# A change to a kernel

A Trainium2 kernel in raw Bass. Each change is traced through the code before it is run; then its result is given, and at the end why.

## The inputs

From the reference program:

~~~python
D_MODEL = 1024
BATCH = 1
SEQ = 512
DEPTH = 2
D_MIX = D_MODEL
W_CONV = D_MIX // 4
W_GLA = D_MIX // 4
W_MLA = D_MIX // 4
W_CFM = D_MIX // 4
SC_WIDTH = 3
GLA_HEADS = 4
GLA_DV = W_GLA // GLA_HEADS
GLA_DK = GLA_DV // 2
GLA_LOWRANK = 16
GLA_TAU = 16.0
GLA_CHUNK = 64
MLA_HEADS = 4
MLA_V_DIM = W_MLA // MLA_HEADS
MLA_NOPE = 64
MLA_ROPE = 32
MLA_Q_RANK = 256
MLA_KV_RANK = 128
ROPE_BASE = 10000.0
Q_BLOCK = 128
CFM_WIDTH = 31
D_FF = 2816
FFN_CONV_WIDTH = 3
DN_ALPHA = (2.0 * DEPTH) ** 0.25
DN_BETA = (8.0 * DEPTH) ** -0.25
EPS = 1e-5
SPLIT_SIZES = (
    W_CONV, W_CONV, W_CONV,
    GLA_HEADS * GLA_DK, GLA_HEADS * GLA_DK, W_GLA, W_GLA,
    GLA_LOWRANK, GLA_LOWRANK,
    MLA_Q_RANK, MLA_KV_RANK, MLA_ROPE,
    2 * W_CFM,
)
D_IN = sum(SPLIT_SIZES)
CHUNK = 64
N_MEM = 256
ROPE_THETA = 10000.0
LN_EPS = 1e-5
POOL_GROUPS = 4
POOL_GROUP_DIM = 128
POOL_WINDOWS = (2, 4, 8, 16)
POOL_WIDTH = POOL_GROUPS * POOL_GROUP_DIM
ATT_HEADS = 8
ATT_HEAD_DIM = 64
def setup_inputs(seed=0):
    out = dict(first_inputs(seed))
    for name, value in second_inputs(seed + 1).items():
        if name != "x":
            out[name + "_2"] = value
    return out
def setup_inputs(seed=0):
    import zlib
    import numpy as np
    out = dict(_drawn_inputs(seed))
    spreads = {}
    factors = {'b_gla_a': 5.862,
     'g_gla_head': 10.802,
     'g_mla_q': 5.06,
     'g_cfm_ln': 16.157,
     'b_cfm_ln': 11.242,
     'b_in_2': 6.198,
     'pool_scale_2': 8.989}
    for name, (base, spread) in spreads.items():
        noise = np.random.default_rng([zlib.crc32(name.encode()), seed]).standard_normal(out[name].shape)
        drawn = base * np.exp(spread * noise) if base else spread * noise
        out[name] = __import__('jax').numpy.asarray(drawn.astype(out[name].dtype))
    for name, factor in factors.items():
        out[name] = (out[name] * factor).astype(out[name].dtype)
    return out
~~~

## The kernel

This version passes the check below. Parts that the changes do not touch are left out, as marked.

~~~python
from contextlib import ExitStack
import concourse.bass as bass
from concourse import mybir
P = 128
S = 512
NT = S // P
D = 1024
KC = D // P
L = 2
F32 = mybir.dt.float32
F32R = mybir.dt.float32r
I32 = mybir.dt.int32
# ... lines 13 to 16 left out
ADD, SUB, MUL, MAX, MIN = ALU.add, ALU.subtract, ALU.mult, ALU.max, ALU.min
# ... lines 18 to 27 left out
MH, NOPE, ROPE, MD = 4, 64, 32, 96
R0 = NOPE
MLA_SCALE = MD ** -0.5
NE, NG = 16, 4
# ... lines 32 to 35 left out
K_ID, K_SWA, K_SWB, K_TRF, K_TRB, K_HEAD, K_BLK, K_FREQ, K_CNT, K_REV, K_TOK, K_BNO, K_END = (
# ... lines 37 to 40 left out
def shape_constants():
# ... lines 42 to 47 left out
    c[i ^ 32, K_SWB + i] = 1.0
# ... lines 49 to 68 left out
COUNTS = {
# ... lines 70 to 73 left out
    "h_st": (0, 0, 4),
# ... lines 75 to 95 left out
    "ga_mm": (0, 2, 0),
    "kd_tr": (0, 2, 0),
    "gla_scores": (0, 8, 0),
# ... lines 99 to 105 stand in the diff
    "at_tr": (0, 16, 32),
    "at_out": (0, 16, 32),
    "tok_tr": (0, 4, 4),
    "tile_sum": (0, 6, 3),
    "mem_tr": (0, 0, 4),
    "iw_tr": (0, 0, 1),
    "ix_s": (0, 0, 24),
    "m_s": (0, 0, 16),
# ... lines 114 to 122 stand in the diff
    "tab_sin": (1, 0, 0),
    "par_ld": (0, 13, 9),
    "proj_ev": (0, 16, 21),
# ... lines 126 to 151 left out
    "gt_sig": (0, 0, 25),
    "mg_hi": (0, 0, 8),
    "rb_ld": (0, 0, 4),
    "rt_sc": (0, 0, 1),
# ... lines 156 to 159 left out
    "gt_use": (0, 0, 26),
# ... lines 161 to 175 left out
    "head_rope": (0, 5, 13),
# ... lines 177 to 197 left out
    "mg_lo": (0, 0, 8),
    "rt_oh": (0, 0, 1),
    "be_ok": (0, 0, 1),
    "slot_oh": (0, 0, 1),
    "rt_dest": (0, 0, 1),
# ... lines 203 to 219 left out
    def __init__(self, name, sem, step=1):
        self.name, self.sem, self.step = name, sem, step
# ... lines 222 to 224 left out
    def at(self, lane, k):
        layer_is = self.counts[lane.block]
        if lane.block == 2 and self.paced:
            layer_is -= self.paced * TURN_MAX
            k = lane.past * self.paced + k
        return lane.layer * (layer_is * self.step) + (self.first[lane.block] + k) * self.step
    def up(self, lane):
        lane.raised[self] = lane.raised.get(self, 0) + 1
        return self.step
    def last(self, lane, back=0):
        k = lane.raised[self] - back
        if lane.turn is not None:
            k = lane.turn[1] * TURNS.get(lane.turn[0], {}).get(self.name, 0) + k
        return self.at(lane, k)
class Lane:
    def __init__(self, eng, began):
        self.eng, self.began = eng, began
# ... lines 242 to 261 left out
    def alone(self, value):
        value = self.eng.to_reg(value) if self.block else value
        self.eng.wait_ge(self.began, 1)
        return value
class Stream:
# ... lines 267 to 303 left out
    def load(self, sp, j, parts, turn=0, size=RAW):
        assert len(parts) == 2
        sp.eng.wait_ge(self.split, sp.alone(self.number(sp, j, turn, size) + 1))
        for dst, src in parts:
            sp.eng.dma_start(dst, src).then_inc(self.loaded[j % RAW], 16)
# ... lines 309 to 337 left out
class Feed:
# ... lines 339 to 356 left out
    def load(self, sp, n, src):
# ... lines 358 to 361 left out
        sp.eng.dma_start(dst, src).then_inc(self.loaded[n % self.RAW // 2], 16)
# ... lines 363 to 384 left out
def flat(ap):
    return ap.rearrange("p a b -> p (a b)")
def over(ap, shape):
    return ap.broadcast_to(shape)
def build(nc, t, out):
    ctx = ExitStack()
    with ctx:
# ... lines 392 to 395 left out
        def signal(name, step=1):
            return Signal(name, sem(name), step)
# ... lines 398 to 402 left out
        konst = sb("konst", [P, K_END])
        gb = sb("gb", [P, 2, D])
        cosA, sinA = sb("cosA", [P, S]), sb("sinA", [P, S])
        cosB, sinB = sb("cosB", [P, S]), sb("sinB", [P, S])
# ... lines 407 to 410 left out
        ones = sb("ones", [P, P])
# ... lines 412 to 418 left out
        ident = konst[:, K_ID:K_ID + P]
        bank = [ctx.enter_context(nc.psum_tensor(f"bank{i}", [P, S], F32)) for i in range(8)]
# ... lines 421 to 465 left out
        spare = flat(glu[:])[:, 0:NT * W]
# ... lines 467 to 471 left out
        ld, ld_x = signal("ld_start", 16), signal("ld_x", 16)
        v_step, a_step = signal("v_step"), signal("a_step")
        set_up = signal("set_up")
        tab_arg, tab_sin, tab_mm, tab_ev = signal("tab_arg"), signal("tab_sin"), signal("tab_mm"), signal("tab_ev")
        gb_ld = signal("gb_ld", 16)
        norm_var, norm_sd, norm_z = signal("norm_var"), signal("norm_sd"), signal("norm_z")
        tile_sum = signal("tile_sum")
        norm_tr, norm_hi, norm_lo = signal("norm_tr"), signal("norm_hi"), signal("norm_lo")
        par_ld = signal("par_ld", 16)
        par_tr, par_col = signal("par_tr"), signal("par_col")
        proj_ev = signal("proj_ev")
        ga_mm, la_part, la_x, gexp = signal("ga_mm"), signal("la_part"), signal("la_x"), signal("gexp")
        gv_ev = signal("gv_ev")
        rms_in, rms_sq, rms_mm, rms_rs = signal("rms_in"), signal("rms_sq"), signal("rms_mm"), signal("rms_rs")
        y_val, y_hi, y_lo = signal("y_val"), signal("y_hi"), signal("y_lo")
        cfm_mm, cfm_ln, c_done = signal("cfm_mm"), signal("cfm_ln"), signal("cfm_conv")
        kd_val, kd_tr, kd_ev = signal("kd_val"), signal("kd_tr"), signal("kd_ev")
        g_q, g_s, g_m, g_o, g_st, g_state, g_oev = (signal(n) for n in (
            "gla_q", "gla_scores", "gla_masked", "gla_out", "gla_kv", "gla_state", "gla_out_read"))
        tok_ms, tok_sd, tok_y, tok_tr, tok_hi, tok_lo = (signal(n) for n in (
            "tok_ms", "tok_sd", "tok_y", "tok_tr", "tok_hi", "tok_lo"))
        c_val, c_h, c_l = signal("c_val"), signal("c_h"), signal("c_l")
        head_ev, head_sw, head_rope, k_cp, v_ev = (signal(n) for n in (
# ... lines 495 to 502 left out
        def norm_v(V, n, last_unit, summed=None):
# ... lines 504 to 518 left out
            def variance(i):
                V.eng.wait_ge(v_step.sem, V.alone(v_step.last(V)))
                V.eng.bn_aggr(mv[:, i, :], flat(stats[:, i, :, :])).then_inc(norm_var.sem, norm_var.up(V))
# ... lines 522 to 572 left out
        def norm_a(A, n, held=True, rows_scaled=None):
# ... lines 574 to 634 left out
        def chunk(T, units, j, out_bank, cols=slice(0, P), turn=0, size=RAW, kc=KC, n=S, src=None, between=None):
# ... lines 636 to 664 left out
        GA, KR, CQ, CKV = SLOT[12], SLOT[12], SLOT[13], SLOT[15]
# ... lines 666 to 723 left out
        def rows_products(T, tile, first, count, held, x_hi, x_lo, late=None, order=None, ready=None):
# ... lines 725 to 781 left out
        def tensor1(T):
            pe = T.eng
            begun_units(T, LAST, 0)
            def projected(k):
# ... lines 786 to 791 left out
                elif k >= 14:
                    T.eng.wait_ge(proj_ev.sem, proj_ev.at(T, k))
                elif k >= 2:
                    T.eng.wait_ge(proj_ev.sem, proj_ev.at(T, k if k == 8 else k - 1))
# ... lines 796 to 807 left out
            def values(j):
                wh, wl = ring.weights(T, U_GV + j)
                if j == 0:
                    T.eng.wait_ge(v_ev.sem, v_ev.at(T, 2))
                    T.eng.wait_ge(head_rope.sem, head_rope.at(T, 5))
# ... lines 813 to 824 left out
            def dense_work():
                for what, k, _ in BEGUN:
# ... lines 827 to 830 left out
                    elif what == "mean":
                        T.eng.wait_ge(proj_ev.sem, proj_ev.at(T, 13))
# ... lines 833 to 848 left out
            def gla_scores(n):
# ... lines 850 to 855 left out
                pe.matmul(bank[B_GS][:], eqk[:, d, 1, c * P:c * P + P], flat(qbd[:]), start=True, stop=True).then_inc(g_s.sem, g_s.up(T))
# ... lines 857 to 878 left out
            T.eng.wait_ge(proj_ev.sem, proj_ev.at(T, 4))
# ... lines 880 to 892 left out
            def swap(r):
                if r >= 2:
                    T.eng.wait_ge(head_rope.sem, head_rope.at(T, r - 1))
                src = qh[0:MD, r, :] if r < MH else proj[0:MD, KR, :]
                pe.matmul(bank[4 + r % 2][0:MD, :], konst[0:MD, K_SWA:K_SWA + MD], src, start=True, stop=True).then_inc(head_sw.sem, head_sw.up(T))
# ... lines 898 to 909 left out
            T.eng.wait_ge(proj_ev.sem, proj_ev.at(T, 7))
# ... lines 911 to 954 left out
            T.eng.wait_ge(proj_ev.sem, proj_ev.at(T, 16))
# ... lines 956 to 980 left out
        def squares_a(A, srcs):
            for i, src in enumerate(srcs):
                A.eng.activation(sq[:, i, :], src, ACT.Square).then_inc(rms_sq.sem, rms_sq.up(A))
        def rstd_a(A, r, b, scale=1.0):
# ... lines 985 to 990 left out
        def gain_a(A, first, dst, src):
            for i in range(2):
                A.eng.wait_ge(y_val.sem, y_val.at(A, first + i + 1))
                A.eng.activation(xT_hi[:, dst + i, :], src[i], ACT.Copy, scale=col(G_BR + dst + i)).then_inc(y_hi.sem, y_hi.up(A))
# ... lines 995 to 1001 left out
        def scalar1(A):
# ... lines 1003 to 1021 left out
            def evicted(k):
                unit_done(U_OF[k])
                c = ORDER[k]
                act.activation(proj[:, SLOT[c], :], bank[CHUNK_BANK[k]][:], ACT.Sigmoid if c in (1, 3) else ACT.Copy).then_inc(proj_ev.sem, proj_ev.up(A))
# ... lines 1026 to 1031 left out
            A.eng.wait_ge(proj_ev.sem, proj_ev.last(A))
# ... lines 1033 to 1064 left out
            A.eng.wait_ge(head_rope.sem, head_rope.at(A, 5))
# ... lines 1066 to 1089 left out
            for n in range(17):
                if n:
# ... lines 1092 to 1094 left out
                    act.activation(flat(pT[(n - 1) % 2][:]), bank[B_TR][:], ACT.Copy).then_inc(at_te.sem, at_te.up(A))
# ... lines 1096 to 1155 left out
        def tap_of(i, s, tap):
            first = W_UP + 22 * (s % 2) + s // 2 + tap * 44
            return flat(pcol[:, first:].rearrange("p (n a) -> p n a", a=1)[:, bass.ds(i * 2, 1), :])
        def gain_v(V, first, dst, src):
            for i in range(2):
                V.eng.wait_ge(y_hi.sem, y_hi.at(V, first + i + 1))
                V.eng.scalar_tensor_tensor(xT_lo[:, dst + i, :], src[i], col(G_BR + dst + i),
                                                  xT_hi[:, dst + i, :].bitcast(F32), MUL, SUB).then_inc(y_lo.sem, y_lo.up(V))
        def tok_ms_v(V, w, src):
            V.eng.tensor_tensor(spare, flat(src[:]), flat(src[:]), MUL).then_inc(v_step.sem, v_step.up(V))
# ... lines 1166 to 1168 left out
        def tok_y_v(V, k, src):
# ... lines 1170 to 1172 left out
            V.eng.tensor_tensor(src[:], src[:], over(gst[:, 32:36].unsqueeze(2), [P, NT, W]), MUL).then_inc(tok_y.sem, tok_y.up(V))
# ... lines 1174 to 1179 left out
        def vector1(V):
# ... lines 1181 to 1188 left out
            def short_conv(i):
                c, hh, b = (proj[:, SLOT[x + i], :] for x in (6, 8, 4))
                V.eng.wait_ge(proj_ev.sem, proj_ev.at(V, POS[4 + i] + 1))
# ... lines 1192 to 1202 left out
            def conformer(count):
                for _ in range(min(count, len(taps))):
                    tap, i = taps.pop(0)
                    w = col(W_CF + 2 * tap + i)
                    if tap == 0:
                        V.eng.wait_ge(proj_ev.sem, proj_ev.at(V, POS[2 * i + 1] + 1))
# ... lines 1209 to 1229 left out
            for hh in range(MH + 1):
                r = qh[R0:MD, hh, :] if hh < MH else proj[R0:MD, KR, :]
                o = r if hh < MH else kh[R0:MD, 0, :]
                V.eng.wait_ge(head_sw.sem, head_sw.at(V, hh + 1))
                v.tensor_tensor(turn, bank[4 + hh % 2][R0:MD, :], sinA[R0:MD, :], MUL).then_inc(v_step.sem, v_step.up(V))
                v.tensor_tensor(r, r, cosA[R0:MD, :], MUL).then_inc(v_step.sem, v_step.up(V))
                V.eng.wait_ge(v_step.sem, v_step.last(V))
                v.tensor_tensor(o, r, turn, ADD).then_inc(head_rope.sem, head_rope.up(V))
                V.eng.wait_ge(head_rope.sem, head_rope.last(V))
            V.eng.wait_ge(la_part.sem, la_part.at(V, 4))
            for d in range(2):
                v.scalar_tensor_tensor(lax[:, d, :], lax[:, d, :], 0.0, qikd[:, d, 0, :], MIN, SUB).then_inc(v_step.sem, v_step.up(V))
                V.eng.wait_ge(v_step.sem, v_step.last(V))
                for c in range(NT):
                    cs = slice(c * P, c * P + P)
                    v.tensor_tensor_scan(eqk[:, d, 0, cs], ones[:], lax[:, d, cs], 0.0, MUL, ADD).then_inc(v_step.sem, v_step.up(V))
# ... lines 1246 to 1276 left out
            head = konst[:, K_HEAD:K_HEAD + GH].unsqueeze(2)
# ... lines 1278 to 1280 left out
            def gla_read(n):
# ... lines 1282 to 1291 left out
                elif n == 3:
                    v.memset(state[:], 0.0).then_inc(g_state.sem, g_state.up(V))
                    V.eng.wait_ge(g_state.sem, g_state.last(V))
            def gla_mask(n):
                d = n // 4
                if n % 4 != 3:
                    V.eng.wait_ge(g_st.sem, g_st.at(V, n + 1 if n < 4 else n))
                    v.tensor_tensor(stnew[:], bank[B_GKV][:, 0:W], konst[:, K_BLK:K_BLK + W], MUL).then_inc(v_step.sem, v_step.up(V))
                    V.eng.wait_ge(v_step.sem, v_step.last(V))
                V.eng.wait_ge(g_s.sem, g_s.at(V, n + 1))
                tri = konst[:, K_TRF + P * d:K_TRF + P * d + P].unsqueeze(1)
# ... lines 1303 to 1305 left out
            def gla_heads():
                og16 = flat(og[:]).rearrange("p (g n) -> p g n", n=GVD)
# ... lines 1308 to 1397 left out
        ROPED, POOL0, MQ_0 = 13, 13, 17
# ... lines 1399 to 1409 left out
        qk = s5("qk", [P, 8, S])
        vv = s5("vv", [P, NT, S])
        iq = s5("iq", [P, 4, S])
# ... lines 1413 to 1418 left out
        up = s5("up", [P, 4, S])
# ... lines 1420 to 1444 left out
        feed = Feed(sem, [wt[:, i, :] for i in range(Feed.RAW)],
                    *([w[:, i, :] for i in range(2)] + [flat(x[:, 4 + 2 * i:6 + 2 * i, :]) for i in range(2)]
# ... lines 1447 to 1454 left out
        oh = s7("oh", [P, 3, NT, NE])
# ... lines 1456 to 1469 left out
        work = [flat(mk[:, x:x + 2, :]) for x in (0, 2)]
        prow_b = vv[:, 0, 0:P]
        v_bias = mvv[:, 0, :]
        iwT = mvv[0:AH, 1, :]
        rel = [up[:, x, :] for x in range(2)]
# ... lines 1475 to 1481 stand in the diff
        h_dram = nc.dram_tensor("h_rows", (S, D), F32).ap()
        mem_tr, mem_hi, mem_lo, iw_fm, iw_tr, iw_ev, mk_ev, mv_ev, pool_hi, pool_lo = (signal(n) for n in (
            "mem_tr", "mem_hi", "mem_lo", "iw_fm", "iw_tr", "iw_ev", "mk_ev", "mv_ev", "pool_hi", "pool_lo"))
# ... lines 1485 to 1497 stand in the diff
        OUT2_HOMES = [flat(x[:, c:c + 2, :]) for x, c in ((d_lo, 0), (d_lo, 2), (bm_lo, 0), (bm_lo, 2), (b_lo, 0), (b_lo, 2), (b_hi, 8), (b_hi, 10))]
        ring.hold(2, U2_OUT + 4, [U2_OUT - 1] * 4, OUT2_HOMES)
        def loads2(E):
# ... lines 1501 to 1505 left out
            def pairs(j0, src, c0):
                for j in range(4):
                    dst = ring.raw[(j0 + j) % RAW][:, :].rearrange("p (k n) -> p k n", k=2)
                    ring.load(E, j0 + j, [(dst[:, k:k + 1, :], src[:, 2 * j + k:2 * j + k + 1, c0:c0 + S]) for k in range(2)])
# ... lines 1510 to 1535 left out
            def expert_load(n):
                w, e, k = Feed.UNITS[n]
                if w < 2:
                    src = t[("w1_2", "w3_2")[w]][bass.ds(l, 1), e, :, :].rearrange("o (p k) n -> (o p) k n", p=P)[:, 2 * k:2 * k + 2, :]
                else:
                    src = t["w2_2"][bass.ds(l, 1), e, :, :].rearrange("o (k p) n -> (o p) k n", p=P)[:, k, :]
                feed.load(E, n, src)
            E.eng.wait_ge(mg_lo.sem, E.alone(mg_lo.at(E, KC)))
# ... lines 1544 to 1547 left out
            for i in range(NT):
                E.eng.wait_ge(norm_z.sem, E.alone(norm_z.at(E, i + 1)))
                sp.dma_start(h_dram[i * P:i * P + P, :], h[:, i, :]).then_inc(h_st.sem, h_st.up(E))
            for n in range(Feed.RAW, len(Feed.UNITS)):
                expert_load(n)
            E.eng.wait_ge(be_ok.sem, E.alone(be_ok.at(E, 1)))
# ... lines 1554 to 1556 left out
            with sp.Fori(0, NOV) as bb:
                E.loop("sp_moe", bb)
                with E.eng.If(bb < E.turns):
# ... lines 1560 to 1563 left out
                    for i in range(6):
                        if i < 4:
                            src = (w1, w3)[i // 2][bass.ds(le, 1), :, 4 * (i % 2):4 * (i % 2) + 4, :].rearrange("o p k n -> (o p) k n")
                            dst = wt[:, 2 * i:2 * i + 2, :].rearrange("p a (k n) -> p (a k) n", n=S)
                        else:
                            src = w2[bass.ds(le, 1), :, 2 * (i % 2):2 * (i % 2) + 2, :].rearrange("o p k n -> (o p) k n")
                            dst = wt[:, 2 * i:2 * i + 2, :]
                        sp.dma_start(dst, src).then_inc(ov_wt.sem, ov_wt.up(E))
                E.loop_end(NOV)
        def splits2(G):
# ... lines 1574 to 1584 left out
            G.eng.wait_ge(rt_dest.sem, G.alone(rt_dest.at(G, 1)))
            G.eng.wait_ge(h_st.sem, G.alone(h_st.at(G, 4)))
# ... lines 1587 to 1602 left out
            G.eng.wait_ge(be_ok.sem, G.alone(be_ok.at(G, 1)))
# ... lines 1604 to 1639 left out
        def tensor2(T):
            pe = T.eng
            begun_units(T, LAST, 0)
            def vectors_turned():
                T.eng.wait_ge(par_ld.sem, T.alone(par_ld.at(T, PAR2)))
# ... lines 1645 to 1651 stand in the diff
                        for m in range(2):
# ... lines 1653 to 1664 stand in the diff
                i, c = 1 + n // AH, n % AH // 2
                if n == 0:
                    T.eng.wait_ge(head_rope.sem, head_rope.at(T, 5))
# ... lines 1668 to 1670 left out
                for x, r in enumerate((slice(0, 64), slice(64, P))):
                    pe.matmul(bank[IX_BANK[x]][:, 0:(i + 1) * P], iq[r, c, i * P:i * P + P], ikd[r, 0:(i + 1) * P],
                              start=True, stop=True).then_inc(ix_s.sem, ix_s.up(T))
            for c in range(5):
                if c == 2:
                    vectors_turned()
                if c >= 3:
# ... lines 1678 to 1685 stand in the diff
            last.then_inc(ring.done, 1)
# ... lines 1687 to 1702 stand in the diff
                    for i in range(NT):
                        last = pe.transpose(bank[7][:, AH * i:AH * i + AH], iwT[:, i * P:i * P + P], ident[0:AH, 0:AH])
                    last.then_inc(iw_tr.sem, iw_tr.up(T))
            for c in range(5, 21):
                if c < 8:
                    T.eng.wait_ge(gv_ev.sem, gv_ev.at(T, c - 4))
                else:
                    T.eng.wait_ge(proj_ev.sem, proj_ev.at(T, c - 2))
# ... lines 1711 to 1718 stand in the diff
            for j in range(4):
                if j >= 2:
                    T.eng.wait_ge(mk_ev.sem, mk_ev.at(T, j - 1))
                chunk(T, ring, U2_MK + j, bank[4 + j % 2], n=NM, src=tuple([m[:, k, :] for k in range(KC)] for m in (memT_hi, memT_lo)))
            wh, wl = (w[:, 0:S].rearrange("p (g e) -> p g e", g=4) for w in ring.weights(T, U2_PW))
            T.eng.wait_ge(proj_ev.sem, proj_ev.at(T, 21))
# ... lines 1725 to 1735 left out
            def gate_and_branch(f):
# ... lines 1737 to 1741 left out
                if f > 16:
                    T.eng.wait_ge(gt_use.sem, gt_use.at(T, f - 1))
                elif f:
                    T.eng.wait_ge(gt_sig.sem, gt_sig.at(T, f))
                yield from passes(u, KC, [xT_hi[:, k, :] for k in range(KC)], [xT_lo[:, k, :] for k in range(KC)], bank[gate][:])
                if 0 < f <= 16:
                    T.eng.wait_ge(gt_use.sem, gt_use.at(T, f))
# ... lines 1749 to 1799 left out
            for i in range(NT):
                fill(M_PIECES[18 + i])
                T.eng.wait_ge(m_or.sem, m_or.at(T, min(i + 3, 4)))
                if i >= 2:
                    T.eng.wait_ge(tok_lo.sem, tok_lo.at(T, i - 1))
                for c in range(4):
# ... lines 1806 to 1811 stand in the diff
                    nk = (i + 1) * P
                    if u:
                        T.eng.wait_ge(a_sc.sem, a_sc.at(T, 2 * u))
                    for x, r in enumerate((slice(0, 64), slice(64, P))):
                        last = pe.matmul(bank[2 + x][:, 0:nk], qk[r, n, i * P:i * P + P], qk[r, 4 + n, 0:nk], start=True, stop=True)
# ... lines 1817 to 1844 left out
            rows_products(T, 0, U2_OUT, KC, len(OUT2_HOMES) // 2, mT_hi, mT_lo, late=lambda: T.eng.wait_ge(gt_use.sem, gt_use.at(T, 24)),
                          ready=lambda k: T.eng.wait_ge(mg_lo.sem, mg_lo.at(T, k + 1)))
# ... lines 1847 to 1852 left out
                if half == 0:
                    turned_rows(T, NT - 1)
            last.then_inc(ring.done, 1)
# ... lines 1856 to 1869 stand in the diff
                    for k in range(4):
                        last = pe.transpose(bank[y][:, k * P:k * P + P], src[:, 4 * y + k, :], ident)
                    yield last
# ... lines 1873 to 1929 left out
            T.eng.wait_ge(be_ok.sem, T.alone(be_ok.at(T, 1)))
            T.pace(pace)
            with pe.Fori(0, NOV) as bb:
                T.loop("t_moe", bb)
                with T.eng.If(bb < T.turns):
# ... lines 1935 to 1939 left out
                    for w in range(2):
                        for k in range(KC):
                            src = wt[:, 4 * w + k // 2, (k % 2) * S:(k % 2) * S + S]
                            last = pe.matmul(bank[2 + w][:], ov_xT[:, k, :], src, start=k == 0, stop=k == KC - 1)
# ... lines 1944 to 1956 left out
        def gt_sig_done(lane):
            return lane.raised.get(gt_sig, 0)
        def gt_use_done(lane):
            return lane.raised.get(gt_use, 0)
        def scalar2(A):
# ... lines 1962 to 1974 left out
            for m in range(2):
                act.dma_start(memrow[:, m, :], mem[:, m, :]).then_inc(rb_ld.sem, rb_ld.up(A))
            A.eng.wait_ge(par_col.sem, par_col.at(A, 1))
            pdest = [ikd[:]] + [iq[:, c, :] for c in range(4)] + [qk[:, 4 + c, :] for c in range(4)] + [qk[:, c, :] for c in range(4)] \
# ... lines 1979 to 1987 left out
            for c in range(21):
                if 5 <= c < SCORED:
                    for _ in range(12 if c == 5 else 4):
                        relu()
                A.eng.wait_ge(ring.done, ring.products(A, V_CH[c]))
# ... lines 1993 to 1998 stand in the diff
                if c >= 19:
                    if c == 19:
                        A.eng.wait_ge(ring.hi_made, A.alone(ring.hi_is(A, U2_MK - 1)))
                    ring.high(A, U2_MK + c - 19)
                if c == ROPED + 2:
# ... lines 2004 to 2024 left out
            def sigmoids(upto):
                for _ in range(upto - gt_sig_done(A)):
# ... lines 2027 to 2029 left out
                    if f >= 2:
                        A.eng.wait_ge(gt_use.sem, gt_use.at(A, f - 1))
                    act.activation(sg[f % 2][:], bank[gate_banks(f)[0]][:], ACT.Sigmoid, bias=col(B_GT + 8 * n + d)).then_inc(gt_sig.sem, gt_sig.up(A))
# ... lines 2033 to 2053 left out
            for u in range(NT * PAIRS + 3):
# ... lines 2055 to 2062 left out
                if 0 < u <= NT * PAIRS:
                    for k in (2 * u - 2, 2 * u - 1):
# ... lines 2065 to 2068 left out
                        act.activation(flat(apT[k % 2])[:, 0:nk], bank[4 + k % 2][:, 0:nk], ACT.Copy).then_inc(at_te.sem, at_te.up(A))
# ... lines 2070 to 2080 left out
            for k in range(KC):
                A.eng.wait_ge(gt_use.sem, gt_use.at(A, 17 + k if k < 2 else 24))
                act.activation(mT_hi[k], merged[k], ACT.Copy).then_inc(mg_hi.sem, mg_hi.up(A))
# ... lines 2084 to 2087 left out
            act.dma_start(rbias[:], over(t["router_bias_2"].rearrange("(o n) -> o n", o=1), [P, NE])).then_inc(rb_ld.sem, rb_ld.up(A))
            act.dma_start(row128[:], t["konst"][:, K_END:K_END + P]).then_inc(rb_ld.sem, rb_ld.up(A))
            A.eng.wait_ge(ring.done, ring.products(A, U2_R))
            act.activation(scT[:], bank[0][0:NE, :], ACT.Sigmoid).then_inc(rt_sc.sem, rt_sc.up(A))
# ... lines 2092 to 2095 left out
            def hidden_high(e):
                A.eng.wait_ge(h_tr.sem, h_tr.at(A, e + 1))
                act.activation(flat(hT_hi[:]), bank[4][:], ACT.Copy).then_inc(h_hi.sem, h_hi.up(A))
# ... lines 2099 to 2124 left out
            A.eng.wait_ge(be_ok.sem, A.alone(be_ok.at(A, 1)))
            A.pace(pace)
            with act.Fori(0, NOV) as bb:
                A.loop("a_moe", bb)
                with A.eng.If(bb < A.turns):
# ... lines 2130 to 2135 left out
                    act.activation(flat(ov_hT[:]), bank[4][:], ACT.Copy).then_inc(ov_read.sem, ov_read.up(A))
# ... lines 2137 to 2141 left out
            for ended in (x_hi, act_h, h_hi, y_ev, gt_sig):
                act.nop().then_inc(ended.sem, ended.up(A))
        def vector2(V):
# ... lines 2145 to 2148 left out
            def memory_low():
                for b in range(4):
                    V.eng.wait_ge(mem_hi.sem, mem_hi.at(V, b + 1))
                    v.tensor_tensor(memT_lo[:, 2 * b:2 * b + 2, :], bank[4 + b][:].rearrange("p (k m) -> p k m", k=2),
# ... lines 2153 to 2163 stand in the diff
                w, x = 2 << g4, up[:, g4, :]
                V.eng.wait_ge(proj_ev.sem, proj_ev.at(V, POOL0 + g4 + 1))
                cur, sh, k = x, 1, 0
                while sh < w:
                    nxt = work[k % 2]
# ... lines 2169 to 2174 left out
                v.tensor_tensor(cur[:, 0:16], cur[:, 0:16], konst[:, K_CNT + 16 * g4:K_CNT + 16 * g4 + 16], MUL).then_inc(v_step.sem, v_step.up(V))
# ... lines 2176 to 2206 left out
            v.tensor_scalar(flat(iwc), bank[7][:, 0:NT * AH], AH ** -0.5, None, MUL).then_inc(iw_ev.sem, iw_ev.up(V))
# ... lines 2208 to 2213 left out
            for c in range(5, ROPED):
# ... lines 2215 to 2236 left out
            def products(upto):
                for _ in range(upto - gt_use_done(V)):
# ... lines 2239 to 2241 left out
                    if f:
                        V.eng.wait_ge(gt_use.sem, gt_use.last(V))
                    V.eng.wait_ge(gt_sig.sem, gt_sig.at(V, f + 1))
                    V.eng.wait_ge(ring.done, ring.products(V, U2_G + 2 * f + 1))
                    if n == 0:
                        v.tensor_tensor(merged[d], sg[f % 2][:], br, MUL).then_inc(gt_use.sem, gt_use.up(V))
                    else:
                        v.tensor_tensor(br, sg[f % 2][:], br, MUL).then_inc(v_step.sem, v_step.up(V))
                        V.eng.wait_ge(v_step.sem, v_step.last(V))
                        v.tensor_tensor(merged[d], merged[d], br, ADD).then_inc(gt_use.sem, gt_use.up(V))
# ... lines 2252 to 2310 left out
            for k in range(KC):
                if k == 2:
                    products(len(GATED))
# ... lines 2314 to 2320 stand in the diff
            v.tensor_tensor(rbi[:], rsc[:], over(rbias[:].unsqueeze(1), [P, NT, NE]), ADD).then_inc(v_step.sem, v_step.up(V))
            V.eng.wait_ge(v_step.sem, v_step.last(V))
            b4 = flat(rbi[:]).rearrange("p (g x) -> p g x", x=4)
# ... lines 2324 to 2337 left out
            def first_best(hot, src, n):
                v.tensor_reduce(rbest[:, :, 0:1], src, AX.X, MAX).then_inc(v_step.sem, v_step.up(V))
                V.eng.wait_ge(v_step.sem, v_step.last(V))
                v.tensor_tensor(hot, src, over(rbest[:, :, 0:1], [P, NT, n]), ALU.is_equal).then_inc(v_step.sem, v_step.up(V))
                V.eng.wait_ge(v_step.sem, v_step.last(V))
                v.tensor_tensor(hot, hot, over(konst[:, K_REV:K_REV + n].unsqueeze(1), [P, NT, n]), MUL).then_inc(v_step.sem, v_step.up(V))
# ... lines 2344 to 2356 left out
            first_best(oh[:, 0, :, :], rbi[:], NE)
            v.scalar_tensor_tensor(rbi[:], oh[:, 0, :, :], 2 * HIDE, rbi[:], MUL, ADD).then_inc(v_step.sem, v_step.up(V))
            V.eng.wait_ge(v_step.sem, v_step.last(V))
# ... lines 2360 to 2366 stand in the diff
            for i in range(1, NT):
                v.tensor_tensor(rbi[:, i, :], rbi[:, i, :], rbi[:, i - 1, :], ADD).then_inc(v_step.sem, v_step.up(V))
                V.eng.wait_ge(v_step.sem, v_step.last(V))
# ... lines 2370 to 2377 left out
            v.tensor_tensor_scan(pend[:], ones[:, 0:NE], nblk[:], 0.0, MUL, ADD).then_inc(v_step.sem, v_step.up(V))
# ... lines 2379 to 2381 left out
            number = konst[:, K_BNO:K_BNO + NE]
# ... lines 2383 to 2390 left out
            for a in range(2):
                v.tensor_tensor(hot2[:], rtmp[:], oh[:, a, :, :], MUL).then_inc(v_step.sem, v_step.up(V))
# ... lines 2393 to 2408 left out
            for a in range(2):
                v.tensor_tensor(slot_b[:, NT * a:NT * a + NT, :], slot_b[:, NT * a:NT * a + NT, :],
                                       over(konst[:, K_TOK:K_TOK + NT].unsqueeze(2), [P, NT, NB + 1]), MUL).then_inc(v_step.sem, v_step.up(V))
# ... lines 2412 to 2418 stand in the diff
            v.tensor_copy(desti[:], dest[:]).then_inc(v_step.sem, v_step.up(V))
            for a in range(2):
                v.tensor_tensor(rtmp[:], rsc[:], oh[:, a, :, :], MUL).then_inc(v_step.sem, v_step.up(V))
# ... lines 2422 to 2432 left out
            v.tensor_tensor(bcmp[:], over(pend[:].unsqueeze(1), [P, NOV, NE]),
                                   over(konst[:, K_BNO:K_BNO + NOV].unsqueeze(2), [P, NOV, NE]), ALU.is_le).then_inc(v_step.sem, v_step.up(V))
# ... lines 2435 to 2437 left out
            v.tensor_scalar(bei[:], bef[:], NE - 1.0, None, MIN).then_inc(be_ok.sem, be_ok.up(V))
# ... lines 2439 to 2443 left out
            def hidden_low(e):
                V.eng.wait_ge(h_hi.sem, h_hi.at(V, e + 1))
                v.tensor_tensor(flat(hT_lo[:]), bank[4][:], flat(hT_hi[:]).bitcast(F32), SUB).then_inc(h_lo.sem, h_lo.up(V))
# ... lines 2447 to 2461 left out
            V.eng.wait_ge(be_ok.sem, V.alone(be_ok.last(V)))
# ... lines 2463 to 2480 left out
            for ended in (x_lo, h_val, h_lo, gt_use, gt_use):
                v.nop().then_inc(ended.sem, ended.up(V))
        def finish(E):
# ... lines 2484 to 2487 left out
            E.eng.wait_ge(h_st.sem, h_st.at(E, NT))
# ... lines 2489 to 2493 left out
        def loads0(E):
# ... lines 2495 to 2498 left out
            sp.dma_start(konst[:], t["konst"][:, 0:K_END]).then_inc(ld.sem, ld.up(E))
            sp.dma_start(proj[0:N_ANGLES, 3, :], t["konst"][0:N_ANGLES, K_TURN:N_KONST]).then_inc(ld.sem, ld.up(E))
            for i in range(NT):
                sp.dma_start(h[:, i, :], x_rows[:, i, :]).then_inc(ld_x.sem, ld_x.up(E))
        def gpsimd0(G):
# ... lines 2504 to 2508 left out
            g.memset(ones[:], 1.0).then_inc(set_up.sem, set_up.up(G))
# ... lines 2510 to 2528 left out
        def scalar0(A):
# ... lines 2530 to 2533 left out
            for n, tab in enumerate((sinA, cosA, sinB, cosB)):
# ... lines 2535 to 2537 left out
        def vector0(V):
# ... lines 2539 to 2543 left out
            freq, quarter, half_pi = (konst[0:N_ANGLES, K_FREQ + k:K_FREQ + k + 1] for k in range(3))
# ... lines 2545 to 2603 left out
def kernel(**inputs):
# ... lines 2605 to 2609 left out
    for name in INPUTS + ["konst"]:
        a = shape_constants() if name == "konst" else np.ascontiguousarray(inputs[name])
# ... lines 2612 to 2617 left out
~~~

## The check

Each version is built for the chip and then run in the instruction-level simulator with its race detector on. The run must end, and the outputs must be finite and agree with the reference within bounds. A version can fail by a data race, a semaphore race, a deadlock, NaN or inf, wrong values, a read of memory that it has not written, or a refusal by the build. The simulator fills memory that was never written with NaN and refuses most reads of bytes that still belong to an earlier tile.

## Change 1, to the kernel above

~~~diff
--- before.py
+++ after.py
@@ -99,7 +99,10 @@
     "gla_kv": (0, 6, 0),
     "gla_out": (0, 8, 0),
     "rms_mm": (0, 5, 0),
-    "head_sw": (0, 5, 13),
+    "head_sw": (0, 5, 0),
+    "turn_ld0": (0, 0, 20),
+    "turn_ld1": (0, 0, 16),
+    "turn_ld2": (0, 0, 16),
     "at_scores": (0, 16, 16),
     "cfm_mm": (0, 1, 0),
     "cfm_conv": (0, 1, 0),
@@ -114,9 +117,7 @@
     "m_t": (0, 0, 16),
     "m_o": (0, 0, 16),
     "a_ot": (0, 0, 4),
-    "rt_tr": (0, 0, 1),
-    "rt_rank": (0, 0, 1),
-    "slot_mm": (0, 0, 1),
+    "rt_mm": (0, 0, 3),
     "gb_ld": (2, 4, 4),
     "norm_sd": (4, 8, 8),
     "norm_hi": (8, 16, 16),
@@ -1475,7 +1476,7 @@
         mem_p, mem_pT = ([mem_pp[:, x + y, :] for x in range(2)] for y in (0, 2))
         apT = [gb[:, 0, x * S:x * S + S].rearrange("p (x t) -> p x t", t=P) for x in range(2)]
         otok = gb[:, 1, 0:S]
-        ikd, turned = cosA, sinA
+        ikd, turned = cosA, [sinA[:], *work]
         sg = [cosA, sinA]
         merged = [(iq, up)[k // 4][:, k % 4, :] for k in range(KC)]
         mT_hi, mT_lo = ([b_hi[:, x + k, :] if k < 2 else xT[:, k, :] for k in range(KC)] for x, xT in ((0, xT_hi), (2, xT_lo)))
@@ -1485,13 +1486,14 @@
         ix_s, ix_rel, ix_use, a_sc, a_or, a_ot, a_oh, a_ol = (signal(n) for n in (
             "ix_s", "ix_rel", "ix_use", "a_sc", "a_or", "a_ot", "a_oh", "a_ol"))
         m_s, m_mx, m_p, m_t, m_te, m_o = (signal(n) for n in ("m_s", "m_mx", "m_p", "m_t", "m_te", "m_o"))
-        gt_sig, gt_use, mg_hi, mg_lo, rt_sc, rt_oh, rt_rank, rt_dest, be_ok, rt_tr, slot_oh, slot_mm = (signal(n) for n in (
-            "gt_sig", "gt_use", "mg_hi", "mg_lo", "rt_sc", "rt_oh", "rt_rank", "rt_dest", "be_ok", "rt_tr", "slot_oh", "slot_mm"))
+        gt_sig, gt_use, mg_hi, mg_lo, rt_sc, rt_oh, rt_mm, rt_dest, be_ok, slot_oh = (signal(n) for n in (
+            "gt_sig", "gt_use", "mg_hi", "mg_lo", "rt_sc", "rt_oh", "rt_mm", "rt_dest", "be_ok", "slot_oh"))
         x_tr, x_hi, x_lo, act_h, h_val, h_tr, h_hi, h_lo, y_ev, yg_use = (signal(n) for n in (
             "x_tr", "x_hi", "x_lo", "act_h", "h_val", "h_tr", "h_hi", "h_lo", "y_ev", "yg_use"))
         ov_begin, ov_products, ov_read, ov_val = (signal(n) for n in ("ov_begin", "ov_products", "ov_read", "ov_val"))
         ov_wt, ov_x, ov_st = (signal(n, 16) for n in ("ov_wt", "ov_x", "ov_st"))
         h_st, rb_ld = (signal(n, 16) for n in ("h_st", "rb_ld"))
+        turn_ld = [signal(f"turn_ld{n}", 16) for n in range(3)]
         PAR2 = 9
         xb_ld, y_st, y_last, yg_sc = signal("xb_ld", 16), signal("y_st", 16), signal("y_last", 16), signal("yg_sc")
         ygl = [signal(f"yg_ld{i}", 16) for i in range(NT)]
@@ -1645,7 +1647,6 @@
                 pe.transpose(bank[7][:, 0:NROWS], prow_b[0:NROWS, :], ident[0:NROWS, 0:NROWS]).then_inc(par_tr.sem, par_tr.up(T))
             def memory_turned():
                 T.eng.wait_ge(rb_ld.sem, T.alone(rb_ld.at(T, 2)))
-                T.eng.wait_ge(head_rope.sem, head_rope.at(T, ROPED))
                 T.eng.wait_ge(ix_rel.sem, ix_rel.at(T, 3 * AH))
                 for b in range(4):
                     for k in range(2):
@@ -1653,12 +1654,6 @@
                             last = pe.transpose(bank[4 + b][:, k * NM + m * P:k * NM + m * P + P],
                                                 memrow[:, m, (2 * b + k) * P:(2 * b + k + 1) * P], ident)
                     last.then_inc(mem_tr.sem, mem_tr.up(T))
-            def swap(r):
-                T.eng.wait_ge(proj_ev.sem, proj_ev.at(T, r + 1))
-                if r >= 2:
-                    T.eng.wait_ge(head_rope.sem, head_rope.at(T, r - 1))
-                src = ikd[:] if r == 0 else iq[:, r - 1, :] if r < 5 else qk[:, r - 1, :] if r < 9 else qk[:, r - 9, :]
-                pe.matmul(bank[4 + r % 2][:], konst[:, K_SWB:K_SWB + P], src, start=True, stop=True).then_inc(head_sw.sem, head_sw.up(T))
             scored = iter(range(0, 3 * AH, 2))
             def index_scores():
                 n = next(scored)
@@ -1678,8 +1673,6 @@
                     T.eng.wait_ge(proj_ev.sem, proj_ev.at(T, c - 2))
                 if c >= SPLIT:
                     chunk(T, ring, V_CH[c], bank[c % 3])
-                if c >= 2:
-                    swap(c - 2)
             wh, wl = (w[:, 0:64].rearrange("p (k c) -> p k c", k=KC) for w in ring.weights(T, U2_IW))
             for k in range(KC):
                 last = triple(pe, bank[7][0:AH, :], wh[:, k, :], wl[:, k, :], xT_hi[:, k, :], xT_lo[:, k, :], k == 0, k == 7)
@@ -1687,16 +1680,14 @@
             for j in range(4):
                 wh, wl = ring.weights(T, U2_V + j)
                 for x, i in enumerate(V_ORDER):
-                    if j == 0 and i < 2:
-                        T.eng.wait_ge(proj_ev.sem, proj_ev.at(T, 4 + i))
+                    if j == 0 and i < 3:
+                        T.eng.wait_ge(proj_ev.sem, proj_ev.at(T, 4 + i if i < 2 else 3))
                     for kk in range(2):
                         k, cs, n = 2 * j + kk, slice(i * P, i * P + P), slice(kk * S, kk * S + S)
                         last = triple(pe, bank[i][:], xT_hi[:, k, cs], xT_lo[:, k, cs], wh[:, n], wl[:, n], k == 0, k == 7)
                     if x == NT - 1:
                         last.then_inc(ring.done, 1)
-                    if j == 0 and x % 2:
-                        swap(3 + x // 2)
-                    elif (j, x) in ((1, 1), (2, 0), (2, 2), (3, 1)):
+                    if (j, x) in ((1, 1), (2, 0), (2, 2), (3, 1)):
                         index_scores()
                 if j == 0:
                     T.eng.wait_ge(iw_fm.sem, T.alone(iw_fm.at(T, 1)))
@@ -1711,8 +1702,6 @@
                 if c < SCORED:
                     index_scores()
                 chunk(T, ring, V_CH[c], bank[c % 3], between=index_scores if c < SCORED else None)
-                if 7 <= c < ROPED + 2:
-                    swap(c - 2)
                 if c == ROPED + 2:
                     memory_turned()
             T.eng.wait_ge(mem_lo.sem, mem_lo.at(T, 4))
@@ -1806,6 +1795,7 @@
                     last = pe.transpose(bank[6 + i % 2][:, c * P:c * P + P], om[:, i, c * P:c * P + P], ident)
                 last.then_inc(tok_tr.sem, tok_tr.up(T))
             T.eng.wait_ge(tok_lo.sem, tok_lo.at(T, 4))
+            T.eng.wait_ge(head_rope.sem, head_rope.at(T, ROPED))
             for u in range(NT * PAIRS + 3):
                 if u < NT * PAIRS:
                     i, n = u // PAIRS, u % PAIRS
@@ -1856,14 +1846,14 @@
             T.eng.wait_ge(rt_sc.sem, T.alone(rt_sc.at(T, 1)))
             for i in range(NT):
                 last = pe.transpose(bank[2][:, NE * i:NE * i + NE], scT[:, i * P:i * P + P], ident[0:NE, 0:NE])
-            last.then_inc(rt_tr.sem, rt_tr.up(T))
+            last.then_inc(rt_mm.sem, rt_mm.up(T))
             T.eng.wait_ge(rt_oh.sem, rt_oh.at(T, 1))
             pe.matmul(bank[1][:, 0:NT * NE], konst[:, K_TRF:K_TRF + P], flat(oh[:, 2, :, :]), start=True, stop=True)
-            pe.matmul(bank[1][:, NT * NE:2 * NT * NE], ones[:], flat(oh[:, 2, :, :]), start=True, stop=True).then_inc(rt_rank.sem, rt_rank.up(T))
+            pe.matmul(bank[1][:, NT * NE:2 * NT * NE], ones[:], flat(oh[:, 2, :, :]), start=True, stop=True).then_inc(rt_mm.sem, rt_mm.up(T))
             T.eng.wait_ge(slot_oh.sem, slot_oh.at(T, 1))
             for n in range(2 * NT):
                 last = pe.matmul(bank[3][:, 0:NB + 1], slot_p[:, n, :], slot_b[:, n, :], start=n == 0, stop=n == 2 * NT - 1)
-            last.then_inc(slot_mm.sem, slot_mm.up(T))
+            last.then_inc(rt_mm.sem, rt_mm.up(T))
             def rows_turned(src):
                 src = src[:].rearrange("p (c k) -> p k c", k=KC)
                 for y in range(2):
@@ -1993,6 +1983,13 @@
                 if POOL0 <= c < MQ_0:
                     A.eng.wait_ge(ix_use.sem, ix_use.at(A, 3 * AH))
                 act.activation(pdest[c], bank[c % 3][:], ACT.Identity, bias=col(COL_OF[c])).then_inc(proj_ev.sem, proj_ev.up(A))
+                if c < ROPED:
+                    A.eng.wait_ge(proj_ev.sem, A.alone(proj_ev.last(A)))
+                    if c >= len(turned):
+                        A.eng.wait_ge(head_rope.sem, head_rope.at(A, c - len(turned) + 1))
+                    there = turn_ld[c % len(turned)]
+                    for q in range(0, P, 32):
+                        act.dma_start(turned[c % len(turned)][q:q + 32, :], pdest[c][q ^ 32:(q ^ 32) + 32, :]).then_inc(there.sem, there.up(A))
                 if c == 4:
                     A.eng.wait_ge(ring.done, ring.products(A, U2_IW))
                     act.activation(iwT, bank[7][0:AH, :], ACT.Identity, bias=pcol[0:AH, IW:IW + 1]).then_inc(iw_fm.sem, iw_fm.up(A))
@@ -2153,11 +2150,13 @@
                                            memT_hi[:, 2 * b:2 * b + 2, :].bitcast(F32), SUB).then_inc(mem_lo.sem, mem_lo.up(V))
             def rope(r):
                 x = ikd[:] if r == 0 else iq[:, r - 1, :] if r < 5 else qk[:, r - 1, :] if r < 9 else qk[:, r - 9, :]
-                V.eng.wait_ge(head_sw.sem, head_sw.at(V, r + 1))
-                v.tensor_tensor(turned[:], bank[4 + r % 2][:], sinB[:], MUL).then_inc(v_step.sem, v_step.up(V))
+                y = turned[r % len(turned)]
+                there = turn_ld[r % len(turned)]
+                V.eng.wait_ge(there.sem, V.alone(there.at(V, 4 * (r // len(turned)) + 4)))
+                v.tensor_tensor(y, y, sinB[:], MUL).then_inc(v_step.sem, v_step.up(V))
                 v.tensor_tensor(x, x, cosB[:], MUL).then_inc(v_step.sem, v_step.up(V))
                 V.eng.wait_ge(v_step.sem, v_step.last(V))
-                v.tensor_tensor(x, x, turned[:], ADD).then_inc(head_rope.sem, head_rope.up(V))
+                v.tensor_tensor(x, x, y, ADD).then_inc(head_rope.sem, head_rope.up(V))
                 if r + 1 < ROPED:
                     V.eng.wait_ge(head_rope.sem, V.alone(head_rope.last(V)) if r in (8, 10) else head_rope.last(V))
             def pool(g4):
@@ -2314,7 +2313,7 @@
                 V.eng.wait_ge(mg_hi.sem, mg_hi.at(V, k + 1))
                 v.tensor_tensor(mT_lo[k], merged[k], mT_hi[k].bitcast(F32), SUB).then_inc(mg_lo.sem, mg_lo.up(V))
             norm_v(V, 0, U2_OUT + KC - 1)
-            V.eng.wait_ge(rt_tr.sem, rt_tr.at(V, 1))
+            V.eng.wait_ge(rt_mm.sem, rt_mm.at(V, 1))
             v.tensor_copy(flat(rsc[:]), bank[2][:, 0:NT * NE]).then_inc(v_step.sem, v_step.up(V))
             V.eng.wait_ge(v_step.sem, v_step.last(V))
             V.eng.wait_ge(rb_ld.sem, rb_ld.at(V, 4))
@@ -2360,7 +2359,7 @@
             first_best(oh[:, 1, :, :], rbi[:], NE)
             v.tensor_tensor(oh[:, 2, :, :], oh[:, 0, :, :], oh[:, 1, :, :], ADD).then_inc(rt_oh.sem, rt_oh.up(V))
             V.eng.wait_ge(rt_oh.sem, rt_oh.last(V))
-            V.eng.wait_ge(rt_rank.sem, rt_rank.at(V, 1))
+            V.eng.wait_ge(rt_mm.sem, rt_mm.at(V, 2))
             rank = bank[1][:, 0:NT * NE].rearrange("p (i e) -> p i e", i=NT)
             v.tensor_copy(rbi[:], bank[1][:, NT * NE:2 * NT * NE].rearrange("p (i e) -> p i e", i=NT)).then_inc(v_step.sem, v_step.up(V))
             V.eng.wait_ge(v_step.sem, v_step.last(V))
@@ -2412,7 +2411,7 @@
             v.tensor_tensor(slot_p[:], over(d128[:].unsqueeze(2), [P, 2 * NT, P]),
                                    over(row128[:].unsqueeze(1), [P, 2 * NT, P]), ALU.is_equal).then_inc(slot_oh.sem, slot_oh.up(V))
             V.eng.wait_ge(slot_oh.sem, slot_oh.last(V))
-            V.eng.wait_ge(slot_mm.sem, slot_mm.at(V, 1))
+            V.eng.wait_ge(rt_mm.sem, rt_mm.at(V, 3))
             v.tensor_copy(slots[:], bank[3][:, 0:NB + 1]).then_inc(rt_dest.sem, rt_dest.up(V))
             for n in range(Feed.SPLIT):
                 feed.low(V, n)
~~~

### Trace

1. The hunks in order.
 - COUNTS: `head_sw` block 2 goes 13→0. `turn_ld0/1/2` are added with 20/16/16. `rt_tr`, `rt_rank` and `slot_mm` become `rt_mm` with 3.
 - `turned` goes from `sinA` to the list `[sinA[:], *work]`, where `work` is two halves of `mk`.
 - Signals are declared to match.
 - `memory_turned` loses its wait on `head_rope` ROPED.
 - `swap` on PE (banks 4 and 5) and its three call sites go.
 - The value products gain a wait for i == 2.
 - The attention loop gains the `head_rope` ROPED wait.
 - Three PE increments become `rt_mm`.
 - ACT issues four DMAs per c < 13 into `turned[c % 3]`.
 - `rope` waits for them and multiplies in place.
 - Three V waits are renamed.

2. Is the permutation the same? `c[i ^ 32, K_SWB + i] = 1.0` as the stationary operand gives out[i] = src[i ^ 32]. The DMA for q = 0 copies rows 32:64 into 0:32. q = 32 copies 0:32 into 32:64, q = 64 copies 96:128, and q = 96 copies 64:96. The rows match, and `sinB` is applied afterwards as before.

3. Do the DMA sources and the rope operands name the same tensors? `pdest` is ikd, iq 0..3, qk 4..7, qk 0..3. `x` in `rope` is ikd, iq[r-1], qk[r-1] for r = 5..8 (4..7), then qk[r-9] for r = 9..12 (0..3). They are equal for all 13.

4. Counts. Slot 0 serves r = 0, 3, 6, 9, 12: five times four is 20. Slot 1 serves 1, 4, 7, 10: 16. Slot 2 serves 2, 5, 8, 11: 16. `there.at(V, 4 * (r // 3) + 4)` at r = 0 asks 4·16 = 64, at r = 7 (slot 1) 12·16 = 192, at r = 12 20·16 = 320. Each `dma_start` raises 16. Layer 1 adds the base of the full count, which is the number really raised. The counts agree.

5. Can partial DMA completions of different trips meet one wait? The Trainium skill's DMA page warns that two DMAs in flight on one semaphore can fill each other's count. The four DMAs of one r share a semaphore, but the wait is for all four together. Those of r + 3 are issued only after `head_rope.at(A, c - 3 + 1)`: c = 3 waits for 1, c = 7 for 5, c = 12 for 10. That increment follows rope r's wait on the same semaphore, so every wait is met by exactly its own set.

6. Does the DMA read `pdest[c]` before ACT has written it? The same engine wrote it, and issue order would not be enough. `A.eng.wait_ge(proj_ev.sem, A.alone(proj_ev.last(A)))` waits for completion. On the other side, V changes `x` in place only after the wait on `there`, so the DMA's reads are over. V's own view of ACT's write follows through the same chain.

7. Within `rope`: the product into `y` and that into `x` touch different bytes. `v_step.last` is awaited before the add, and `head_rope.last` before the next rope. The reuse of `y` by the next DMA is behind `head_rope` for that r. Ordered.

8. Is `mk` free from c = 1? `work` is also used by `pool`, which waits `proj_ev` 14 and above. If `pool` stands after rope 12 on V, the DMAs into `work` (last c = 11) have been awaited by ropes 10 and 11 before it. The place of `pool` on V is left out. A pool before rope 10 would wait for eviction 13, which stands behind DMA 12 and rope 9. The printed loop `for c in range(5, ROPED)` suggests all ropes come first. Earlier owners of the bytes of `mk` are not printed; the previous layer's cross-attention reads lie in the previous trip of block 2.

9. Is `sinA` free at c = 0? Its readers before the first trip of block 2 are block 1 ropes on V, before the block 1 products and the norm that feeds block 2; before the second trip they are also the ropes and the gate products (`sg[1]`) of block 2 on V. `ikd` is `cosA`, read in the same V loop and already written by ACT at c = 0 in the passing version. The new DMA comes after that activation, so it has the same cover.

10. Later writer of `sinA`: `sg[1]` by ACT at gate f = 1, against rope 12 (slot 0). The old chain through `memory_turned` is gone. PE still waits `mem_lo.at(T, 4)` before the later products. `memory_low` had to stand after rope 12 on V, since its data formerly required `head_rope` ROPED. ACT waits for gate products after that. Closed by the `mem_lo` wait.

11. PSUM. Banks 4 and 5 lose the swaps, so `memory_turned` no longer needs ropes for them. Bank 7 was read by `iw_ev` on V. The remaining wait is `ix_rel` 24. The relus have two `rel` buffers and V consumes them with `iwc`, so 24 relus imply V passed `iw_ev`, given that the left-out relu waits `ix_use`. A new reader of banks 4 to 7 does not appear.

12. Bank 2 in the value products: formerly `swap(2)` waited `proj_ev` 3, which covered the eviction of c = 2. The new line waits 4, 5, 3 for i = 0, 1, 2, which are the evictions of c = 3, 4, 2 from banks 0, 1, 2. Correct.

13. Readers of rotated data. Index scores keep `head_rope` 5, covering ikd and iq 0..3. The qk tiles are read in the attention loop, and the added ROPED wait stands before it. Nothing printed reads qk sooner.

14. Does the removed wait expose `memT_hi`? ACT may now write it before rope 12. ACT itself has waited `ix_use` 24 and rope 9 by then. What shares its bytes is left out; no printed line shows an overlap with V's rope operands.

15. Deadlock. DMA 3 waits rope 0, which needs only DMA 0. DMA 7 waits rope 4, before which V needs no relu, because scores n = 0 require `head_rope` 5. At c = 8 ACT has finished all 24 relus (12, then 4 before each of c = 6, 7, 8 if SCORED is 9), then waits rope 5. The old PE order blocked chunk r + 5 on rope r. Now PE may run to chunk r + 6 before ACT's stall binds, so product waits in left-out V code are no tighter. No cycle in the printed lines.

16. `rt_mm`: all three increments are on PE. V waits 1, then makes `rt_oh`, then waits 2, then makes `slot_oh`, then waits 3. Each increment after the first is behind V's own signal, so the merge is exact.

17. Legality. SBUF to SBUF on the ACT queue is plain HWDGE, whose partitions come from dim 0 in blocks of 32. The Trainium skill says a cast DMA must be issued from GpSimd, so `mk` must be plain float32. Its declaration is left out, but `work` already served as vector scratch. V's two SBUF inputs both start at partition 0. The semaphores grow by one net (+3, +1, −3); the total is not printed.

18. No fault is found. The riskiest new access is the DMA into `turned[c % 3]` over bytes rope c − 3 still reads, closed by `A.eng.wait_ge(head_rope.sem, head_rope.at(A, c - len(turned) + 1))`. What remains is the unseen overlay of `mk` and of `memT_hi`, where a data race would be the likeliest failure. The forecast is a pass.

Verdict before the run: it passes the check (chance of passing: 77 in 100).

### Result

The version passed the check. It also gave the right result on a Trainium2 chip.

## Why change 1 passed

A near version failed with a semaphore race:

~~~text
SemaphoreRace: DVE (I-18452) waits for semaphore $247 turn_ld >= 64, which can be met by Activation (I-14554) (incremented it to 16), Activation (I-14555) (incremented it to 32), Activation (I-14556) (incremented it to 48), Activation (I-14557) (incremented it to 64) and also by Activation (I-14556) (incremented it to 48), Activation (I-14557) (incremented it to 64), Activation (I-14566) (incremented it to 80), Activation (I-14567) (incremented it to 96): on hardware the wait may pass after either.
~~~

From that version to this one (the hunks that bear on the fault; 6 others are left out):

~~~diff
--- before.py
+++ after.py
@@ -101,5 +101,7 @@
     "rms_mm": (0, 5, 0),
     "head_sw": (0, 5, 0),
-    "turn_ld": (0, 0, 52),
+    "turn_ld0": (0, 0, 20),
+    "turn_ld1": (0, 0, 16),
+    "turn_ld2": (0, 0, 16),
     "at_scores": (0, 16, 16),
     "cfm_mm": (0, 1, 0),
@@ -1487,11 +1487,12 @@
             "ix_s", "ix_rel", "ix_use", "a_sc", "a_or", "a_ot", "a_oh", "a_ol"))
         m_s, m_mx, m_p, m_t, m_te, m_o = (signal(n) for n in ("m_s", "m_mx", "m_p", "m_t", "m_te", "m_o"))
-        gt_sig, gt_use, mg_hi, mg_lo, rt_sc, rt_oh, rt_rank, rt_dest, be_ok, rt_tr, slot_oh, slot_mm = (signal(n) for n in (
-            "gt_sig", "gt_use", "mg_hi", "mg_lo", "rt_sc", "rt_oh", "rt_rank", "rt_dest", "be_ok", "rt_tr", "slot_oh", "slot_mm"))
+        gt_sig, gt_use, mg_hi, mg_lo, rt_sc, rt_oh, rt_mm, rt_dest, be_ok, slot_oh = (signal(n) for n in (
+            "gt_sig", "gt_use", "mg_hi", "mg_lo", "rt_sc", "rt_oh", "rt_mm", "rt_dest", "be_ok", "slot_oh"))
         x_tr, x_hi, x_lo, act_h, h_val, h_tr, h_hi, h_lo, y_ev, yg_use = (signal(n) for n in (
             "x_tr", "x_hi", "x_lo", "act_h", "h_val", "h_tr", "h_hi", "h_lo", "y_ev", "yg_use"))
         ov_begin, ov_products, ov_read, ov_val = (signal(n) for n in ("ov_begin", "ov_products", "ov_read", "ov_val"))
         ov_wt, ov_x, ov_st = (signal(n, 16) for n in ("ov_wt", "ov_x", "ov_st"))
-        h_st, rb_ld, turn_ld = (signal(n, 16) for n in ("h_st", "rb_ld", "turn_ld"))
+        h_st, rb_ld = (signal(n, 16) for n in ("h_st", "rb_ld"))
+        turn_ld = [signal(f"turn_ld{n}", 16) for n in range(3)]
         PAR2 = 9
         xb_ld, y_st, y_last, yg_sc = signal("xb_ld", 16), signal("y_st", 16), signal("y_last", 16), signal("yg_sc")
@@ -1987,6 +1988,7 @@
                     if c >= len(turned):
                         A.eng.wait_ge(head_rope.sem, head_rope.at(A, c - len(turned) + 1))
+                    there = turn_ld[c % len(turned)]
                     for q in range(0, P, 32):
-                        act.dma_start(turned[c % len(turned)][q:q + 32, :], pdest[c][q ^ 32:(q ^ 32) + 32, :]).then_inc(turn_ld.sem, turn_ld.up(A))
+                        act.dma_start(turned[c % len(turned)][q:q + 32, :], pdest[c][q ^ 32:(q ^ 32) + 32, :]).then_inc(there.sem, there.up(A))
                 if c == 4:
                     A.eng.wait_ge(ring.done, ring.products(A, U2_IW))
@@ -2150,5 +2152,6 @@
                 x = ikd[:] if r == 0 else iq[:, r - 1, :] if r < 5 else qk[:, r - 1, :] if r < 9 else qk[:, r - 9, :]
                 y = turned[r % len(turned)]
-                V.eng.wait_ge(turn_ld.sem, V.alone(turn_ld.at(V, 4 * r + 4)))
+                there = turn_ld[r % len(turned)]
+                V.eng.wait_ge(there.sem, V.alone(there.at(V, 4 * (r // len(turned)) + 4)))
                 v.tensor_tensor(y, y, sinB[:], MUL).then_inc(v_step.sem, v_step.up(V))
                 v.tensor_tensor(x, x, cosB[:], MUL).then_inc(v_step.sem, v_step.up(V))
~~~

Each `rope(r)` waits for four DMAs that fetch the half-swapped rows, while ACT may already have issued the next rope's four. This is where the version could most easily have broken.

In the near version every group raised one `turn_ld`. ACT waits on `head_rope` only from `c >= len(turned)`, so the groups of c = 0, 1 and 2 can be in flight together. The message shows the `turn_ld` wait for 64 met by I-14554 to I-14557, or by I-14556, I-14557, I-14566 and I-14567. The last two are likely from the group of c = 1. V could then multiply `turned[0]` before all its rows had landed.

Here `there = turn_ld[c % len(turned)]` gives each buffer its own semaphore. A group raises it by 4 · 16 = 64. The group of c + 3 on the same semaphore is issued only after `A.eng.wait_ge(head_rope.sem, head_rope.at(A, c - len(turned) + 1))`, and rope c raises that count after passing its own wait. Slot 0 serves 0, 3, 6, 9 and 12 up to 320; slots 1 and 2 end at 256. No foreign increment can meet a wait.

The message reports the fault, and the Trainium skill's page "DMA: Bandwidth & Descriptors" states the rule against it: one semaphore per in-flight slot.

The trace in hindsight. The forecast was right. Step 5 decided it: it named the shared-semaphore hazard and closed it with the per-slot semaphore and the `head_rope` wait. The near version had the same `head_rope` wait and lacked the per-slot semaphores.

Recounted: 20/16/16 DMAs; waits of 64, 192 and 320 for r = 0, 7 and 12; `head_rope` 1, 5 and 10 for c = 3, 7 and 12; 24 relus.

Step 12 rightly tied the new `i < 3` wait to bank 2, formerly covered by `swap(2)`.

Steps 8, 9, 11, 14, 15 and 17 rested partly on left-out lines: the place of `pool`, earlier owners of `mk` and `sinA`, the relu body, what `memT_hi` overlays, the dtype of `mk`, the semaphore total. The pass settles these for the checker. The chip run gave right values, but does not prove every possible ordering there.

To carry over. When an on-engine step is replaced by several DMAs per trip into rotating buffers, check that groups that can be in flight together and are awaited separately use separate semaphores, and that a semaphore's next group is issued only after its previous wait has passed or after all the increments which that wait counts have arrived.
